# A change to a kernel

A Trainium2 kernel in raw Bass. Each change is traced through the code before it is run; then its result is given, and at the end why.

## The inputs

From the reference program:

~~~python
D_MODEL = 1024
BATCH = 1
SEQ = 256
DEPTH = 1
HEAD_DIM = 64
DIFF_HEADS = 4
DIFF_V_DIM = 2 * HEAD_DIM
DSA_HEADS = 4
DSA_LATENT = 128
DSA_V_DIM = 64
IDX_HEADS = 8
IDX_DIM = 32
DSA_TOPK_MAX = 256
MOBA_HEADS = 4
MOBA_BLOCK = 256
MOBA_TOPK_MAX = 3
N_BUCKETS = 32
MAX_DISTANCE = 128
N_BIAS_HEADS = DIFF_HEADS + DSA_HEADS + MOBA_HEADS
D_FF = 4 * D_MODEL
Q_BLOCK = 128
MOBA_Q_CHUNK = 32
EPS = 1e-6
A_Q = DIFF_HEADS * 2 * HEAD_DIM
A_K = DIFF_HEADS * 2 * HEAD_DIM
A_V = DIFF_HEADS * DIFF_V_DIM
B_Q = DSA_HEADS * DSA_LATENT
B_KV = DSA_LATENT
B_IQ = IDX_HEADS * IDX_DIM
B_IK = IDX_DIM
B_IW = IDX_HEADS
C_QKV = MOBA_HEADS * HEAD_DIM
G_COLS = 3 * D_MODEL
SPLIT_SIZES = (A_Q, A_K, A_V, B_Q, B_KV, B_IQ, B_IK, B_IW, C_QKV, C_QKV, C_QKV, G_COLS)
IN_COLS = A_Q + A_K + A_V + B_Q + B_KV + B_IQ + B_IK + B_IW + 3 * C_QKV + G_COLS
DEPTH_2 = 2
EXPAND = 2
D_MIX = EXPAND * D_MODEL
D_CONV = D_MIX // 2
D_RET = D_MIX - D_CONV
CONV_GROUPS = 8
CONV_K = 3
RET_HEADS = 8
def setup_inputs(seed=0):
    out = dict(first_inputs(seed))
    for name, value in second_inputs(seed + 1).items():
        if name != "x":
            out[name + "_2"] = value
    return out
def setup_inputs(seed=0):
    import zlib
    import numpy as np
    out = dict(_drawn_inputs(seed))
    spreads = {}
    factors = {'gate_b': 8.0, 'diff_subln': 3.589, 'dsa_kv_norm': 5.648}
    for name, (base, spread) in spreads.items():
        noise = np.random.default_rng([zlib.crc32(name.encode()), seed]).standard_normal(out[name].shape)
        drawn = base * np.exp(spread * noise) if base else spread * noise
        out[name] = __import__('jax').numpy.asarray(drawn.astype(out[name].dtype))
    for name, factor in factors.items():
        out[name] = (out[name] * factor).astype(out[name].dtype)
    return out
~~~

## The kernel

This version passes the check below. Parts that the changes do not touch are left out, as marked.

~~~python
import math
from contextlib import ExitStack
import numpy as np
import concourse.bass as bass
from concourse import mybir
F32 = mybir.dt.float32
F32R = mybir.dt.float32r
I32 = mybir.dt.int32
ALU = mybir.AluOpType
ACT = mybir.ActivationFunctionType
AX = mybir.AxisListType
P = 128
D = 1024
T = 256
KC = D // P
QT = T // P
HD = 64
NH = 4
LAYERS = 2
RH = 8
TOPK = 64
EPS = 1e-6
NEG = -1.0e30
TAKEN = -3.0e38
# ... lines 25 to 50 left out
for _name, _n in (("c", 8), ("ada_b", 48), ("norm_mix", 8), ("gate_b", 24), ("subln", 1), ("kv_norm", 1),
# ... lines 52 to 57 left out
class Chain:
    def __init__(self, eng, sem):
        self.eng, self.sem, self.n, self.g, self.per, self.start = eng, sem, 0, None, 0, 0
    def __call__(self, ins):
        self.n += 1
        ins.then_inc(self.sem, 1)
        self.eng.wait_ge(self.sem, lin(self.g, self.per, self.n))
# ... lines 65 to 70 left out
def build(nc, xT, weights, ada, cols, dl, relb, onehot, ident_d, flip_d, cmask_d, decay, positions, w_uv, out):
    with ExitStack() as ctx:
        _build(nc, ctx, xT, weights, ada, cols, dl, relb, onehot, ident_d, flip_d, cmask_d, decay, positions, w_uv, out)
def _build(nc, ctx, xT, weights, ada, cols, dl, relb, onehot, ident_d, flip_d, cmask_d, decay, positions, w_uv, out):
    def tile_in(stack, name, shape, dt=F32):
        return stack.enter_context(nc.sbuf_tensor(name, shape, dt))
    def keep(name, shape, dt=F32):
        return tile_in(ctx, name, shape, dt)
# ... lines 79 to 84 stand in the diff
    w_hi = keep("w_hi", [P, SLOTS, KC * P], F32R)
    w_lo = keep("w_lo", [P, SLOTS, KC * P], F32R)
    vec = keep("vec", [P, N_COLS])
    mod = keep("mod", [P, 6, KC])
    ident = keep("ident", [P, P])
    ones = keep("ones", [P, P])
    flip = keep("flip", [P, P])
# ... lines 92 to 95 left out
    subln = keep("subln", [P, 1])
# ... lines 97 to 101 left out
    with ExitStack() as early:
        prob = tile_in(early, "prob", [P, 4, 3 * P])
    sq = keep("sq", [P, 2, 2, T])
    acc = keep("acc", [P, 2, T])
    ph1 = ExitStack()
    p1 = lambda name, shape, dt=F32: tile_in(ph1, name, shape, dt)
    ada_raw = p1("ada_raw", [P, 2, 2 * D])
    ada_acc = p1("ada_acc", [P, D])
    v_tok = p1("v_tok", [P, NH, QT, P])
    cv_tok = p1("cv_tok", [P, 2, QT, P])
    stA = ExitStack()
    pA = lambda name, shape, dt=F32: tile_in(stA, name, shape, dt)
    iwf = pA("iwf", [8, T])
    iw = pA("iw", [P, QT, 8])
    iqT = pA("iqT", [P, 2, T])
    ikT = pA("ikT", [P, T])
# ... lines 118 to 124 stand in the diff
    kvT = p1("kvT", [P, T])
    kv_tok = p1("kv_tok", [P, QT, P])
    o_mid = p1("o_mid", [P, T])
    bqT = p1("bqT", [P, NH, T])
    ob_hi = p1("ob_hi", [P, 2, T], F32R)
    ob_lo = p1("ob_lo", [P, 2, T], F32R)
    oc_hi = p1("oc_hi", [P, 2, T], F32R)
    oc_lo = p1("oc_lo", [P, 2, T], F32R)
# ... lines 133 to 138 stand in the diff
    ckT = pB("ckT", [P, 2, T])
    vf = pB("vf", [P, 2, T])
    score = pB("score", [P, 3 * P])
    top8 = pB("top8", [P, 8])
    o_raw = pB("o_raw", [P, NH, T])
    cmask = pB("cmask", [P, T])
    probT = pB("probT", [P, 2, 3 * P])
    o_var = pB("o_var", [P, NH, T])
# ... lines 147 to 151 left out
    stC = ExitStack()
    pC = lambda name, shape, dt=F32: tile_in(stC, name, shape, dt)
    oa_hi = pC("oa_hi", [P, NH, T], F32R)
    oa_lo = pC("oa_lo", [P, NH, T], F32R)
    merged = pC("merged", [P, KC, T])
    part = pC("part", [P, 2, T])
    m_hi = pC("m_hi", [P, KC, T], F32R)
    m_lo = pC("m_lo", [P, KC, T], F32R)
    stC.close()
# ... lines 161 to 168 stand in the diff
    hot = p0("hot", [N_BUCKETS + 1, 3 * P])
    tab_s = p0("tab_s", [12, 3 * P])
    pos_i = p0("pos_i", [P, T], I32)
# ... lines 172 to 178 stand in the diff
    pad3 = p2("pad3", [P, 5, D])
    h_hi = p2("h_hi", [P, 32, T], F32R)
    h_lo = p2("h_lo", [P, 32, T], F32R)
# ... lines 182 to 184 left out
    ph3 = ExitStack()
    p3 = lambda name, shape, dt=F32: tile_in(ph3, name, shape, dt)
# ... lines 187 to 197 left out
    vtr = p3("vtr", [P, 2, QT, P])
# ... lines 199 to 206 left out
    tab_d = nc.dram_tensor("tab_scratch", [12, 3 * P], F32, kind="Internal").ap()
    mm = [ctx.enter_context(nc.psum_tensor(f"mm{i}", [P, 512], F32)) for i in range(4)]
    ps_s = [ctx.enter_context(nc.psum_tensor(f"ps_s{i}", [P, 512], F32)) for i in range(2)]
    ps_t = ctx.enter_context(nc.psum_tensor("ps_t", [P, 512], F32))
# ... lines 211 to 217 stand in the diff
        s_done s_taken max_ready exp_ready p_ready t_done pt_ready o_done o_taken vt_done vt_ready
        uv_done uv_taken osq_ready ostat_done ovar_ready orstd_ready ofin_ready oah_ready oal_ready
        obh_ready
        m_ready mh_ready ml_ready sq_ready
        hh_ready hl_ready x_final
        rot_ready rv_tr rv_ready rs_done rs_taken ro_done ret_taken retsq_ready th_ready
        rstat_done rvar_ready rrstd_ready yr_ready yrh_ready mixr_ready yc_ready ych_ready mixc_ready
        start_in ada_used och_ready sq_used rms2_ready rstd2_ready x_new""".split()
# ... lines 226 to 232 stand in the diff
    for h in range(NH):
        for m in range(2):
            maps.append(("a", h, m))
# ... lines 236 to 251 stand in the diff
        sp.dma_start(x[:, :, :], xT).then_inc(S["x_in"], 16)
        def load(g, p):
            src = weights[p] if g is None else weights[bass.ds(g * 4 + p, 1)].rearrange("o p n -> p (o n)")
# ... lines 255 to 261 left out
            sp.dma_start(raw[:, p % RAW_PAIRS, 0:width], src[:, 0:width]).then_inc(raw_in[p % RAW_PAIRS], 16)
        for n in range(8):
            ada_load(sp, n)
# ... lines 265 to 277 left out
    def _(pool):
# ... lines 279 to 297 left out
    def _(pe):
        def unit(g, c, o, rhs_hi, rhs_lo, ready=None, parts=1, first=True, last=True, turn=(8, 2)):
# ... lines 300 to 304 left out
            for q in range(parts):
# ... lines 306 to 308 left out
                for k in range(per):
# ... lines 310 to 312 left out
                    dst = mm[oo % 4][:, 0:T]
# ... lines 314 to 316 left out
                    nc.tensor.matmul(dst, wh, rhs_hi(k), start=a, stop=False)
                    nc.tensor.matmul(dst, wh, rhs_lo(k), start=False, stop=False)
                    i = nc.tensor.matmul(dst, wl, rhs_hi(k), start=False, stop=b)
# ... lines 320 to 333 left out
        for k in range(KC):
            i = nc.tensor.matmul(ps_o[:, 0:T], ones[:, :], x_sq[:, k, :], start=k == 0, stop=k == KC - 1)
        i.then_inc(S["stat_done"], 1)
        def mod_columns(m, n):
            pe.wait_ge(S["ada_used"], KC * (n + 1))
            t_wait("mod_ready", n + 1)
            for j in range(KC):
# ... lines 341 to 346 stand in the diff
            pe.wait_ge(taken[C_IW % 4], 1)
            t_wait("iw_ready", 1)
# ... lines 349 to 361 stand in the diff
                for c in (C_IQ, C_IQ + 1, C_IK):
                    pe.wait_ge(taken[c % 4], c // 4 + 1)
            if n >= 2:
                pe.wait_ge(S["relu_ready"], n - 1)
            else:
                pe.wait_ge(S["bias_ready"], 6)
            nk = P * (t + 1)
            for half in range(2):
                i = nc.tensor.matmul(ps_s[n % 2][:, half * T:half * T + nk],
                                     iqT[32 * hh:32 * hh + 32, half, t * P:(t + 1) * P],
                                     ikT[32 * hh:32 * hh + 32, 0:nk], start=True, stop=True)
            i.then_inc(S["idx_done"], 1)
# ... lines 374 to 378 left out
        def kv_transpose():
            pe.wait_ge(S["kvT_ready"], 1)
            t_wait("kv_tok_ready", 1)
            for t in range(QT):
                i = nc.tensor.transpose(ps_t[:, t * P:(t + 1) * P], kvT[:, t * P:(t + 1) * P], ident[:, :])
            i.then_inc(S["kv_tr"], 1)
        vt_users = [("kv", 0)] + [("a", h) for h in range(NH)] + [("c", j) for j in range(2)]
        def v_transpose(n):
            kind, h = vt_users[n]
            c = C_A + 3 * h + 2 if kind == "a" else C_C + 3 * h + 2
            pe.wait_ge(taken[c % 4], c // 4 + 1)
            t_wait("vt_ready", n)
            for t in range(QT):
                i = nc.tensor.transpose(ps_t[:, t * P:(t + 1) * P], vf[:, n % 2, t * P:(t + 1) * P], ident[:, :])
            i.then_inc(S["vt_done"], 1)
        def q_and_k(r, m):
            kind, h = heads[r]
# ... lines 396 to 401 left out
        def scores(r):
            kind, h = heads[r]
            last_c = {"a": C_A + 3 * h + 1, "b": C_BQ + h, "c": C_C + 3 * (h // 2) + 1}[kind]
            for c in (last_c - 1, last_c):
                pe.wait_ge(taken[c % 4], c // 4 + 1)
            if r == 0:
                pe.wait_ge(S["relu_ready"], 8)
            for e, m in enumerate(maps_of[r]):
                q, k = q_and_k(r, e)
                if m >= 2:
                    pe.wait_ge(S["s_taken"], m - 1)
                bank = ps_s[m % 2]
                nc.tensor.matmul(bank[:, 0:T], q[:, P:T], k, start=True, stop=True)
                nc.tensor.matmul(bank[:, T:T + P], q[:, 0:P], k[:, 0:P], start=True, stop=True)\
                    .then_inc(S["s_done"], 1)
        def prob_transpose(r):
            pe.wait_ge(S["p_ready"], r + 1)
            t_wait("pt_ready", r + 1)
            pm = prob[:, maps_of[r][-1] % 4, :]
            nc.tensor.transpose(ps_t[:, 0:P], pm[:, T:T + P], ident[:, :])
            nc.tensor.transpose(ps_t[:, P:T], pm[:, 0:P], ident[:, :])
            nc.tensor.transpose(ps_t[:, T:T + P], pm[:, P:T], ident[:, :]).then_inc(S["t_done"], 1)
        def outputs(r):
            kind, h = heads[r]
            pe.wait_ge(S["pt_ready"], r + 1)
            o_wait("o_taken", r + 1)
            pt = probT[:, r % 2, :]
            if kind == "a":
                v, dst = v_tok[:, h, :, :], ps_o[:, 0:T]
            elif kind == "b":
                v, dst = kv_tok[:, :, :], ps_o[:, 0:T]
            else:
                e = h % 2
                v, dst = cv_tok[:, h // 2, :, e * HD:(e + 1) * HD], ps_o[e * HD:(e + 1) * HD, 0:T]
            nc.tensor.matmul(dst, v[:, 0, :], pt[:, 0:T], start=True, stop=False)
            nc.tensor.matmul(dst[:, P:T], v[:, 1, :], pt[:, T:T + P], start=False, stop=True)\
                .then_inc(S["o_done"], 1)
        def up_values(h):
            pe.wait_ge(S["o_taken"], NH + h + 1)
            t_wait("uv_taken", h + 1)
            dst = ps_t[HD * (h % 2):HD * (h % 2) + HD, 0:T]
            nc.tensor.matmul(dst, wuv[:, h, :], o_mid[:, :], start=True, stop=True).then_inc(S["uv_done"], 1)
        def subln_stat(h):
            pe.wait_ge(S["osq_ready"], h + 1)
            o_wait("ovar_ready", h + 1)
            nc.tensor.matmul(ps_o[:, 0:T], ones[:, :], o_var[:, h, :], start=True, stop=True)\
# ... lines 448 to 452 left out
        uh = lambda k: u_hi[:, k, :]
        ul = lambda k: u_lo[:, k, :]
        for c in range(N_QKV + N_GATE):
# ... lines 456 to 485 stand in the diff
                subln_stat(SUB_AT[c])
        o = O_BR
        for n, (kind, q) in enumerate(BR_UNITS):
            src_hi, src_lo = {"a": (oa_hi, oa_lo), "b": (ob_hi, ob_lo), "c": (oc_hi, oc_lo)}[kind]
            if n == 0:
                pe.wait_ge(S["oal_ready"], NH)
            if kind == "b":
                pe.wait_ge(S["uv_taken"], NH)
# ... lines 494 to 501 left out
        def norm_stat(n, two=False):
# ... lines 503 to 506 left out
            i.then_inc(S["stat_done"], 1)
# ... lines 508 to 587 left out
    def _(act):
        own = Chain(act, S["act_own"])
        A = nc.scalar.activation
        def high(g, c):
# ... lines 592 to 597 left out
            A(w_hi[:, c % SLOTS, :], r, ACT.Copy).then_inc(S["hi_ready"], 1)
        act.dma_start(relb_s[:, :], relb).then_inc(S["start_in"], 16)
        act.dma_start(hot[:, :], onehot).then_inc(S["start_in"], 16)
        act.dma_start(dlb[:, :], bass.AP(dl.tensor, 0, [[0, P], [1, 4 * HD]])).then_inc(S["start_in"], 16)
        act.dma_start(pos_i[:, :], bass.AP(positions.tensor, 0, [[0, P], [1, T]])).then_inc(S["start_in"], 16)
        act.dma_start(ident[:, :], ident_d).then_inc(S["start_in"], 16)
        act.dma_start(flip[:, :], flip_d).then_inc(S["start_in"], 16)
# ... lines 605 to 611 left out
        A(x_sq[:, :, :], x[:, :, :], ACT.Square).then_inc(S["x_squared"], 1)
# ... lines 613 to 616 left out
        A(tab_s[:, :], ps_t[0:12, 0:3 * P], ACT.Copy).then_inc(S["tab_evac"], 1)
        act.wait_ge(S["tab_evac"], 1)
        act.dma_start(tab_d, tab_s[:, :]).then_inc(S["tab_out"], 16)
        def root(n):
            act.wait_ge(S["var_ready"], n + 1)
            w = 2 if n == 2 else 1
            A(rstd[:, 0:w, :], var[:, 0:w, :], ACT.Sqrt).then_inc(S["rstd_ready"], 1)
        def make_u_hi(m, shift):
            for k in range(KC):
                act.wait_ge(S["t_ready"], KC * m + k + 1)
                if shift is None:
                    A(u_hi[:, k, :], t_u[:, k % 2, :], ACT.Copy).then_inc(S["uhi_ready"], 1)
# ... lines 629 to 641 stand in the diff
        def take(c, dst, w=P):
            A(dst, mm[c % 4][0:w, 0:T], ACT.Copy).then_inc(taken[c % 4], 1)
        def qkv_evac(c):
# ... lines 645 to 667 left out
            else:
                j, e = (c - C_C) // 3, (c - C_C) % 3
                if e == 2:
                    n = 1 + NH + j
                    act.wait_ge(S["vt_done"], n - 2)
# ... lines 673 to 682 stand in the diff
        def act_relu(n):
            t = n // 4
            act.wait_ge(S["idx_done"], n + 1)
            if n >= 2:
                act.wait_ge(S["idx_used"], n - 1)
            nk = P * (t + 1)
            src = ps_s[n % 2][:, :].rearrange("p (e k) -> p e k", e=2)[:, :, 0:nk]
            dst = relu_s[:, n % 2, :].rearrange("p (e k) -> p e k", e=2)[:, :, 0:nk]
            A(dst, src, ACT.Relu).then_inc(S["relu_ready"], 1)
        def act_kv_tok():
            act.wait_ge(S["kv_tr"], 1)
            A(kv_tok[:, :, :], ps_t[:, 0:T], ACT.Copy).then_inc(S["kv_tok_ready"], 1)
        def act_vt(n):
            kind, h = ("a", n - 1) if n <= NH else ("c", n - 1 - NH)
            act.wait_ge(S["vt_done"], n)
            A(v_tok[:, h, :, :] if kind == "a" else cv_tok[:, h, :, :], ps_t[:, 0:T], ACT.Copy)\
                .then_inc(S["vt_ready"], 1)
        def act_exp(m):
            act.wait_ge(S["max_ready"], m + 1)
            p = prob[:, m % 4, :]
            own(A(p[:, 0:T], p[:, 0:T], ACT.Exp, bias=nmax[:, m, 0:1], accum_out=psum_[:, m, 0:1]))
            A(p[:, T:T + P], p[:, T:T + P], ACT.Exp, bias=nmax[:, m, 1:2], accum_out=psum_[:, m, 1:2])\
                .then_inc(S["exp_ready"], 1)
        def act_pt(r):
            act.wait_ge(S["t_done"], r + 1)
            if r >= 2:
                act.wait_ge(S["o_done"], r - 1)
            A(probT[:, r % 2, :], ps_t[:, 0:3 * P], ACT.Copy).then_inc(S["pt_ready"], 1)
        def act_o(r):
            kind, h = heads[r]
            act.wait_ge(S["o_done"], r + 1)
            if kind == "a":
                A(o_raw[:, h, :], ps_o[:, 0:T], ACT.Copy).then_inc(S["o_taken"], 1)
                act.wait_ge(S["o_taken"], r + 1)
                A(o_var[:, h, :], o_raw[:, h, :], ACT.Square).then_inc(S["osq_ready"], 1)
            elif kind == "b":
                if h:
                    act.wait_ge(S["uv_done"], h)
                A(o_mid[:, :], ps_o[:, 0:T], ACT.Copy).then_inc(S["o_taken"], 1)
            else:
                e = h % 2
                A(oc_hi[e * HD:(e + 1) * HD, h // 2, :], ps_o[e * HD:(e + 1) * HD, 0:T], ACT.Copy)\
                    .then_inc(S["och_ready"], 1)
        def act_uv(h):
            e = h % 2
            act.wait_ge(S["uv_done"], h + 1)
            A(ob_hi[e * HD:(e + 1) * HD, h // 2, :], ps_t[e * HD:(e + 1) * HD, 0:T], ACT.Copy)\
                .then_inc(S["obh_ready"], 1)
        def act_gate(c):
# ... lines 732 to 779 stand in the diff
            if kind == "c":
                for j in range(4 * q, 4 * q + 4):
                    act.wait_ge(S["m_ready"], j + 1)
                    A(m_hi[:, j, :], merged[:, j, :], ACT.Copy, scale=0.5).then_inc(S["mh_ready"], 1)
        def square_x(n, j, src, scale=None):
# ... lines 785 to 787 left out
            if scale is None:
                A(sq[:, k % 2, 0, :], src, ACT.Square).then_inc(S["sq_ready"], 1)
            else:
                own(A(sq[:, k % 2, 0, :], src, ACT.Square))
                A(sq[:, k % 2, 1, :], src, ACT.Square, scale=scale).then_inc(S["sq_ready"], 1)
# ... lines 793 to 798 left out
        root(1)
        make_u_hi(1, 3)
        def up_turn(g, base):
            for i in range(8):
# ... lines 803 to 809 left out
                dst = h_hi[:, f, :] if g is None else h_hi[:, bass.ds(g * 8 + f, 1), :][:, 0, :]
                A(dst, relu_h[:, f % 2, :], ACT.Square).then_inc(S["hh_ready"], 1)
                if g is None and i in (2, 4):
                    ada_load(act, 21 + i // 2)
# ... lines 814 to 818 left out
        act.wait_ge(S["mod_ready"], 6)
# ... lines 820 to 830 left out
        A(rstd[:, 1, :], var[:, 1, :], ACT.Sqrt).then_inc(S["rstd2_ready"], 1)
        make_u_hi(2, None)
        for l in range(LAYERS):
# ... lines 834 to 836 left out
            def a_turn(g, n0):
# ... lines 838 to 840 left out
                def v_copy(i, h):
                    if hb + h >= 2:
                        act.wait_ge(S["rv_tr"], lin(g, 2, hb + h - 1))
                    A(vfr[:, h, :], mm[(o0 + i) % 4][:, 0:T], ACT.Copy).then_inc(taken[(o0 + i) % 4], 1)
                def vt_copy(h):
# ... lines 846 to 848 left out
                    A(vtr[:, h, :, :], ps_t[:, 0:T], ACT.Copy).then_inc(S["rv_ready"], 1)
# ... lines 850 to 852 left out
                def o_copy(h):
                    act.wait_ge(S["ro_done"], lin(g, 2, hb + h + 1))
                    n = 2 * n0 + h
                    dst = ret[:, n, :] if g is None else ret[:, bass.ds(g * 2 + n, 1), :][:, 0, :]
                    ds2 = ret_sq[:, n, :] if g is None else ret_sq[:, bass.ds(g * 2 + n, 1), :][:, 0, :]
                    A(dst, ps_o[:, 0:T], ACT.Copy).then_inc(S["ret_taken"], 1)
                    act.wait_ge(S["ret_taken"], lin(g, 2, hb + h + 1))
                    A(ds2, dst, ACT.Square).then_inc(S["retsq_ready"], 1)
# ... lines 861 to 879 left out
            for n in range(4):
                act.wait_ge(S["rvar_ready"], 4 * l + n + 1)
                A(ret_sq[:, 2 * n:2 * n + 2, :], ret_sq[:, 2 * n:2 * n + 2, :], ACT.Sqrt).then_inc(S["rrstd_ready"], 1)
            def b_turn(g):
                c0, o0 = uA + 32, oA + 32
                for e in range(2):
                    for i in range(4):
# ... lines 887 to 889 left out
                        if i == 0:
                            act.wait_ge(taken[(o + 1) % 4], lin(g, 2, (o + 1) // 4 - 1))
                            A(cc[:, e, :], mm[o % 4][:, 0:T], ACT.Copy).then_inc(taken[o % 4], 1)
# ... lines 893 to 896 left out
                        if i == 1:
                            act.wait_ge(S["yr_ready"], lin(g, 2, 8 * l + e + 1))
                            dst = mix_hi[:, bass.ds(g * 2 + KC + e, 1), :][:, 0, :]
                            A(dst, qr[:, e, :], ACT.Copy, scale=0.5).then_inc(S["yrh_ready"], 1)
                        if i == 3:
                            act.wait_ge(S["yc_ready"], lin(g, 2, 8 * l + e + 1))
                            dst = mix_hi[:, bass.ds(g * 2 + e, 1), :][:, 0, :]
                            A(dst, cy[:, e, :], ACT.Copy, scale=0.5).then_inc(S["ych_ready"], 1)
            with act.Fori(0, 4) as g:
                b_turn(g)
            for j in range(KC):
                for q in range(2):
                    c = uA + 64 + 2 * j + q
                    act.wait_ge(S["unit_done"], c + 1)
                    if q == 1:
                        o = oA + 64 + j
                        A(o_out[:, j, :], mm[o % 4][:, 0:T], ACT.Copy).then_inc(taken[o % 4], 1)
# ... lines 914 to 924 left out
    def _(dve):
        own = Chain(dve, S["dve_own"])
        V = nc.vector
        def low(g, c):
# ... lines 929 to 935 left out
            V.tensor_tensor(w_lo[:, s, :], r, w_hi[:, s, :].bitcast(F32), ALU.subtract).then_inc(S["lo_dve"], 4)
# ... lines 937 to 947 left out
        own(V.tensor_scalar(turns[:, :, :], turns[:, :, :], big, None, ALU.subtract))
# ... lines 949 to 956 left out
        own(V.tensor_tensor(lam[:, 4:5], lam[:, 3:4], lam[:, 2:3], ALU.subtract))
        own(V.tensor_scalar(lam[:, 5:6], lam[:, 4:5], LAM_INIT, None, ALU.subtract))
        own(V.tensor_scalar(half_gb[:, :], vec[:, COLS["gate_b"]:COLS["gate_b"] + 24], 0.5, None, ALU.mult))
        own(V.tensor_scalar(subln[:, :], col("subln"), 1.0 - LAM_INIT, None, ALU.mult))
# ... lines 961 to 968 stand in the diff
                ins = V.tensor_scalar(ada_acc[:, :], src, cond[:, k:k + 1], None, ALU.mult)
            else:
                ins = V.scalar_tensor_tensor(ada_acc[:, :], src, cond[:, k:k + 1], ada_acc[:, :], ALU.mult, ALU.add)
            ins.then_inc(S["ada_used"], 1)
            dve.wait_ge(S["ada_used"], a + 1)
        def mod_take(m):
            dve.wait_ge(S["mod_done"], m + 1)
            V.tensor_tensor(mod[:, m, :], ps_t[:, 496:504], vec[:, COLS["ada_b"] + KC * m:COLS["ada_b"] + KC * (m + 1)],
                            ALU.add).then_inc(S["mod_ready"], 1)
        def variance(n, bank):
            w = 2 if n == 2 else 1
            dve.wait_ge(S["stat_done"], n + 1)
            own(V.tensor_scalar(var[:, 0:w, :], bank[:, 0:w * T].rearrange("p (a t) -> p a t", a=w), 1.0 / D, EPS if w == 1 else 0.0, ALU.mult, ALU.add))
# ... lines 982 to 986 left out
        def make_u(m, scale, r, shift):
            def lo(k):
                dve.wait_ge(S["uhi_ready"], KC * m + k + 1)
                hi = u_hi[:, k, :].bitcast(F32)
                if shift is None:
                    V.tensor_tensor(u_lo[:, k, :], t_u[:, k % 2, :], hi, ALU.subtract).then_inc(S["ulo_ready"], 1)
                else:
                    V.scalar_tensor_tensor(u_lo[:, k, :], t_u[:, k % 2, :], mod[:, shift, k:k + 1], hi,
                                           ALU.add, ALU.subtract).then_inc(S["ulo_ready"], 1)
# ... lines 996 to 1014 left out
        dve.wait_ge(S["mod_ready"], 2)
# ... lines 1016 to 1022 left out
        def idx_add(n):
            t, hh = n // 4, n % 4
            dve.wait_ge(S["relu_ready"], n + 1)
            if n == 0:
                dve.wait_ge(S["iw_ready"], 1)
            nk = P * (t + 1)
            dst = score_tile(t)
            for e in range(2):
                src = relu_s[:, n % 2, e * T:e * T + nk]
                prev = dst if (hh or e) else (cmask[:, :] if t else cmask[:, P:T])
                ins = V.scalar_tensor_tensor(dst, src, iw[:, t, hh + 4 * e:hh + 4 * e + 1], prev, ALU.mult, ALU.add)
                if e == 0:
                    own(ins)
                else:
                    ins.then_inc(S["idx_used"], 1)
                    dve.wait_ge(S["idx_used"], n + 1)
        def topk_round(t):
            dst = score_tile(t)
            own(V.max(top8[:, :], dst))
            own(V.match_replace(dst, top8[:, :], dst, TAKEN))
        def kv_norm_var():
            dve.wait_ge(S["kv_stat"], 1)
            own(V.tensor_scalar(var[:, 1, :], ps_o[:, 0:T], 1.0 / P, EPS, ALU.mult, ALU.add))
            V.reciprocal(var[:, 1, :], var[:, 1, :]).then_inc(S["kv_var"], 1)
        def kv_norm():
            dve.wait_ge(S["kv_rstd"], 1)
            V.scalar_tensor_tensor(kvT[:, :], kvf[:, :], col("kv_norm"), rstd[:, 1, :], ALU.mult, ALU.mult)\
                .then_inc(S["kvT_ready"], 1)
        SCALE = {"a": HD ** -0.5, "b": P ** -0.5, "c": HD ** -0.5}
        BIAS = {"a": 0, "b": NH, "c": 2 * NH}
        def logits(m):
            kind, h, _ = maps[m]
            r = heads.index((kind, h))
            dve.wait_ge(S["s_done"], m + 1)
            if m == 0:
                dve.wait_ge(S["bias_ready"], 6)
            if m >= 4:
                dve.wait_ge(S["t_done"], heads.index(maps[m - 4][:2]) + 1)
            p, b, ps = prob[:, m % 4, :], bias[:, BIAS[kind] + h, :], ps_s[m % 2]
            own(V.scalar_tensor_tensor(p[:, 0:T], ps[:, 0:T], SCALE[kind], b, ALU.mult, ALU.add))
            V.scalar_tensor_tensor(p[:, T:T + P], ps[:, T:T + P], SCALE[kind], b[:, P:T], ALU.mult, ALU.add)\
                .then_inc(S["s_taken"], 1)
            dve.wait_ge(S["s_taken"], m + 1)
            if kind == "b":
                own(V.tensor_tensor(p, p, score[:, :], ALU.add))
            own(V.tensor_reduce(nmax[:, m, 0:1], p[:, 0:T], AX.X, ALU.max, negate=True))
            V.tensor_reduce(nmax[:, m, 1:2], p[:, T:T + P], AX.X, ALU.max, negate=True).then_inc(S["max_ready"], 1)
        def normalise(r):
            ms = maps_of[r]
            m = ms[-1]
            dve.wait_ge(S["exp_ready"], m + 1)
            for q in ms:
                own(V.reciprocal(rsum[:, q, :], psum_[:, q, :]))
            p = prob[:, m % 4, :]
            if len(ms) == 1:
                own(V.tensor_scalar(p[:, 0:T], p[:, 0:T], rsum[:, m, 0:1], None, ALU.mult))
                V.tensor_scalar(p[:, T:T + P], p[:, T:T + P], rsum[:, m, 1:2], None, ALU.mult)\
                    .then_inc(S["p_ready"], 1)
                return
            p0 = prob[:, ms[0] % 4, :]
            own(V.tensor_scalar(lnorm[:, r, :], rsum[:, m, :], lam[:, 5:6], None, ALU.mult))
            own(V.tensor_scalar(p[:, 0:T], p[:, 0:T], lnorm[:, r, 0:1], None, ALU.mult))
            own(V.tensor_scalar(p[:, T:T + P], p[:, T:T + P], lnorm[:, r, 1:2], None, ALU.mult))
            own(V.scalar_tensor_tensor(p[:, 0:T], p0[:, 0:T], rsum[:, ms[0], 0:1], p[:, 0:T], ALU.mult, ALU.add))
            V.scalar_tensor_tensor(p[:, T:T + P], p0[:, T:T + P], rsum[:, ms[0], 1:2], p[:, T:T + P],
                                   ALU.mult, ALU.add).then_inc(S["p_ready"], 1)
        def sub_var(h):
            dve.wait_ge(S["ostat_done"], h + 1)
            own(V.tensor_scalar(o_var[:, h, :], ps_o[:, 0:T], 1.0 / P, EPS, ALU.mult, ALU.add))
            V.reciprocal(o_var[:, h, :], o_var[:, h, :]).then_inc(S["ovar_ready"], 1)
        def c_low(h):
            e = h % 2
            s = slice(e * HD, (e + 1) * HD)
            dve.wait_ge(S["och_ready"], h + 1)
            V.tensor_tensor(oc_lo[s, h // 2, :], ps_o[s, 0:T], oc_hi[s, h // 2, :].bitcast(F32), ALU.subtract)\
                .then_inc(S["o_taken"], 1)
        def b_low(h):
            e = h % 2
            s = slice(e * HD, (e + 1) * HD)
# ... lines 1102 to 1151 stand in the diff
        parts_seen = 0
        for n, (kind, q) in enumerate(BR_UNITS):
            parts = 2 if kind == "a" else 4
# ... lines 1155 to 1176 left out
            if kind == "c":
                for j in range(4 * q, 4 * q + 4):
                    dve.wait_ge(S["mh_ready"], j + 1)
                    V.scalar_tensor_tensor(m_lo[:, j, :], merged[:, j, :], 0.5, m_hi[:, j, :].bitcast(F32),
                                           ALU.mult, ALU.subtract).then_inc(S["ml_ready"], 1)
# ... lines 1182 to 1221 left out
        dve.wait_ge(S["mod_ready"], 6)
# ... lines 1223 to 1245 left out
        for l in range(LAYERS):
# ... lines 1247 to 1249 left out
            def a_turn(g, n0):
                c0, o0, hb = uA + 8 * n0, oA + 8 * n0, H + 2 * n0
                def rotate(i, h, dst):
# ... lines 1253 to 1260 left out
                    V.tensor_tensor(dst, rt1[:, :], rt2[:, :], ALU.add).then_inc(S["rot_ready"], 1)
                    n = 2 * (hb + h) + (2 if dst_is_k[0] else 1)
                    dve.wait_ge(S["rot_ready"], lin(g, 4, n))
                def decayed(h):
# ... lines 1265 to 1269 left out
                    V.tensor_tensor(sdec[:, h, :], ps_s[h][:, 0:3 * P], d, ALU.mult).then_inc(S["rs_taken"], 1)
                def silu_z(i, h):
                    n = 2 * n0 + h
                    dst = zsil[:, n, :] if g is None else zsil[:, bass.ds(g * 2 + n, 1), :][:, 0, :]
# ... lines 1274 to 1303 left out
            def b_turn(g):
                c0, o0 = uA + 32, oA + 32
                row = lambda t, off: t[:, bass.ds(g * 2 + off, 1), :][:, 0, :]
                for e in range(2):
                    wcol = lambda tap: vec[:, bass.ds(g * 2 + (COLS["conv"] + 24 * l + 8 * tap + e), 1)]
                    for i in range(4):
# ... lines 1310 to 1340 left out
                        if i == 3:
                            dve.wait_ge(S["ych_ready"], lin(g, 2, 8 * l + e + 1))
                            V.scalar_tensor_tensor(row(mix_lo, e), cy[:, e, :], 0.5, row(mix_hi, e).bitcast(F32),
                                                   ALU.mult, ALU.subtract).then_inc(S["mixc_ready"], 1)
# ... lines 1345 to 1367 left out
                    add_square(n_out + 1, j - 1)
            if not last:
                add_square(n_out + 1, KC - 1)
# ... lines 1371 to 1380 stand in the diff
_rest = 2 * math.pi
for _bits in (8, 11, 24):
    _q = 2.0 ** (math.floor(math.log2(_rest)) + 1 - _bits)
# ... lines 1384 to 1391 left out
def _stream(w_in, w_br_a, w_br_b, w_br_c, w_o, w_ff1, w_ff2, w_in_2, w_out_2):
# ... lines 1393 to 1396 left out
    for h in range(NH):
# ... lines 1398 to 1401 left out
    for kind, q in BR_UNITS:
# ... lines 1403 to 1408 left out
    f = [_units(w_ff2[q * D:(q + 1) * D]) for q in range(4)]
    parts.append(np.stack(f, axis=1).reshape(4 * KC, P, KC * P))
    for l in range(LAYERS):
        m = _units(w_in_2[l]).reshape(8, KC, P, KC * P)
        c_b, c_c, c_x, c_z, r_q, r_k, r_v, r_z = m
        heads = [(r_q, 0), (r_k, 0), (r_v, 0), (r_q, 1), (r_k, 1), (r_v, 1), (r_z, 0), (r_z, 1)]
# ... lines 1415 to 1474 left out
~~~

## The check

Each version is built for the chip and then run in the instruction-level simulator with its race detector on. The run must end, and the outputs must be finite and agree with the reference within bounds. A version can fail by a data race, a semaphore race, a deadlock, NaN or inf, wrong values, a read of memory that it has not written, or a refusal by the build. The simulator fills memory that was never written with NaN and refuses most reads of bytes that still belong to an earlier tile.

## Change 1, to the kernel above

~~~diff
--- before.py
+++ after.py
@@ -79,6 +79,8 @@
     def sem(name):
         return ctx.enter_context(nc.semaphore(name))
     x = keep("x", [P, KC, T])
+    with ExitStack() as early:
+        bias_rev = tile_in(early, "bias_rev", [P, 12, T])
     u_hi = keep("u_hi", [P, KC, T], F32R)
     u_lo = keep("u_lo", [P, KC, T], F32R)
     raw = keep("raw", [P, RAW_PAIRS, 2 * KC * P])
@@ -118,7 +120,6 @@
     relu_s = pA("relu_s", [P, 2, 2 * T])
     kvf = pA("kvf", [P, T])
     kv_sq = pA("kv_sq", [P, T])
-    bias_rev = pA("bias_rev", [P, 12, T])
     stA.close()
     gates = p1("gates", [P, 24, T])
     wuv = p1("wuv", [P, NH, HD])
@@ -133,6 +134,8 @@
     stB = ExitStack()
     pB = lambda name, shape, dt=F32: tile_in(stB, name, shape, dt)
     bias = pB("bias", [P, 12, T])
+    with ExitStack() as early:
+        x_sq = tile_in(early, "x_sq", [P, KC, T])
     aqT = pB("aqT", [P, 2, T])
     akT = pB("akT", [P, 2, T])
     cqT = pB("cqT", [P, 2, T])
@@ -161,8 +164,8 @@
     ph1.close()
     st0 = ExitStack()
     p0 = lambda name, shape, dt=F32: tile_in(st0, name, shape, dt)
-    ada_more = p0("ada_pad", [P, 2, 2 * D])
-    pad2 = p0("pad2", [P, D])
+    p0("pad_ada", [P, 5 * D])
+    ada_more = p0("ada_more", [P, 2, 2 * D])
     dlb = p0("dlb", [P, 4 * HD])
     dlp = p0("dlp", [P, 2 * HD])
     relb_s = p0("relb_s", [N_BUCKETS + 1, 12])
@@ -172,7 +175,6 @@
     pos_f = p0("pos_f", [P, T])
     ang = p0("ang", [P, 2, T])
     turns = p0("turns", [P, 2, T])
-    x_sq = p0("x_sq", [P, KC, T])
     st0.close()
     ph2 = ExitStack()
     p2 = lambda name, shape, dt=F32: tile_in(ph2, name, shape, dt)
@@ -211,7 +213,7 @@
     ps_o = ctx.enter_context(nc.psum_tensor("ps_o", [P, 512], F32))
     names = """raw_in0 raw_in1 raw_in2 raw_in3 small_in x_in tab_out bias_in flip_done bias_ready decay_in stored
         hi_ready lo_pool lo_dve unit_done part_done taken0 taken1 taken2 taken3
-        ada_in0 ada_in1 mod_done mod_ready
+        ada_in0 ada_in1 ada_in2 ada_in3 mod_done mod_ready
         ones_ready act_own dve_own start_act start_dve tab_done tab_evac
         x_squared stat_done var_ready rstd_ready t_ready uhi_ready ulo_ready
         iw_tr iw_ready idx_done relu_ready idx_used kv_squared kv_stat kv_var kv_rstd kvT_ready kv_tr kv_tok_ready
@@ -226,7 +228,7 @@
     S = {n: sem(n) for n in names}
     raw_in = [S[f"raw_in{i}"] for i in range(RAW_PAIRS)]
     taken = [S[f"taken{i}"] for i in range(4)]
-    ada_in = [S["ada_in0"], S["ada_in1"]]
+    ada_in = [S[f"ada_in{i}"] for i in range(4)]
     def col(name, i=0):
         return vec[:, COLS[name] + i:COLS[name] + i + 1]
     maps = []
@@ -236,16 +238,27 @@
     maps += [("b", h, 0) for h in range(NH)] + [("c", h, 0) for h in range(NH)]
     heads = [("a", h) for h in range(NH)] + [("b", h) for h in range(NH)] + [("c", h) for h in range(NH)]
     maps_of = {r: [i for i, m in enumerate(maps) if m[:2] == heads[r]] for r in range(12)}
-    s_at = {r: 11 + 3 * r for r in range(4)} | {4: 23, 5: 26, 6: 29, 7: 32, 8: 35, 9: 37, 10: 39, 11: 41}
-    t_at = {r: s_at[r] + 2 for r in range(12)}
-    o_at = {r: s_at[r] + 3 for r in range(12)}
-    MOD_AT = {8: 2, 16: 3, 24: 4}
-    SUB_AT = {16 + 3 * h: h for h in range(NH)}
+    s_at = {12 + 3 * r: r for r in range(12)}
+    exp_at = {c + 1: r for c, r in s_at.items()}
+    norm_at = {c + 2: r for c, r in s_at.items()}
+    t_at = {c + 3: r for c, r in s_at.items()}
+    o_at = {c + 4: r for c, r in s_at.items()}
+    SUB_AT = {17 + 3 * h: h for h in range(NH)}
+    UV_AT = {29 + 3 * h: h for h in range(NH)}
+    VT_AT = {13 + 3 * h: 1 + h for h in range(NH)} | {25: 5, 28: 6}
+    ADA_AT = 26
+    MOD_AT = {ADA_AT + KC * (m - 1): m for m in (2, 3, 4)}
+    ROOT_AT, FIN_AT, OAH_AT, OAL_AT = 30, 31, 35, 37
     block = ctx.enter_context(nc.Block())
+    def ada_slot(n):
+        if n < 8:
+            return (ada_raw if n % 4 < 2 else ada_more)[:, n % 2, :], n % 4, n // 4 + 1
+        return ada_raw[:, n % 2, :], n % 2, n // 2 - 1
     def ada_load(eng, n):
-        if n >= 2:
-            eng.wait_ge(S["ada_used"], 2 * n - 2)
-        eng.dma_start(ada_raw[:, n % 2, :], ada[n]).then_inc(ada_in[n % 2], 16)
+        dst, q, _ = ada_slot(n)
+        if n >= 4:
+            eng.wait_ge(S["ada_used"], 2 * n - (6 if n < 8 else 2))
+        eng.dma_start(dst, ada[n]).then_inc(ada_in[q], 16)
     @block.sync
     def _(sp):
         sp.dma_start(vec[:, :], cols).then_inc(S["small_in"], 16)
@@ -341,6 +354,13 @@
                 i = nc.tensor.matmul(ps_t[:, 496 + j:497 + j], ada_acc[:, j * P:(j + 1) * P], ones[:, 0:1],
                                      start=True, stop=True)
             i.then_inc(S["mod_done"], 1)
+        for n in range(6):
+            if n == 0:
+                pe.wait_ge(S["bias_in"], 16)
+            if n >= 2:
+                pe.wait_ge(S["bias_ready"], n - 1)
+            nc.tensor.matmul(ps_s[n % 2][:, :], flip[:, :], bias_rev[:, 2 * n:2 * n + 2, :], start=True, stop=True)\
+                .then_inc(S["flip_done"], 1)
         mod_columns(0, 0)
         mod_columns(1, 1)
         def iw_transpose():
@@ -349,13 +369,6 @@
             for t in range(QT):
                 i = nc.tensor.transpose(ps_t[:, 8 * t:8 * t + 8], iwf[:, t * P:(t + 1) * P], ident[0:8, 0:8])
             i.then_inc(S["iw_tr"], 1)
-        def bias_flip(n):
-            if n == 0:
-                pe.wait_ge(S["bias_in"], 16)
-            if n >= 2:
-                pe.wait_ge(S["bias_ready"], n - 1)
-            nc.tensor.matmul(ps_s[n % 2][:, :], flip[:, :], bias_rev[:, 2 * n:2 * n + 2, :], start=True, stop=True)\
-                .then_inc(S["flip_done"], 1)
         def index_scores(n):
             t, hh = n // 4, n % 4
             if n == 0:
@@ -456,30 +469,22 @@
             unit(None, c, c, uh, ul, ready=u_ready(0) if c == 0 else None)
             if c == 1:
                 iw_transpose()
-            if 1 <= c <= 3:
-                bias_flip(2 * c - 2)
-                bias_flip(2 * c - 1)
-            if 4 <= c <= 7:
-                index_scores(2 * (c - 4))
-                index_scores(2 * (c - 4) + 1)
+            if 4 <= c <= 11:
+                index_scores(c - 4)
             if c == 5:
                 kv_stat()
             if c == 9:
                 kv_transpose()
-            for n, cn in VT_AT.items():
-                if cn == c:
-                    v_transpose(n)
+            if c in VT_AT:
+                v_transpose(VT_AT[c])
             if c in MOD_AT:
                 mod_columns(MOD_AT[c], MOD_AT[c])
-            for r in range(12):
-                if s_at[r] == c:
-                    scores(r)
-            for r in range(12):
-                if o_at[r] == c:
-                    outputs(r)
-            for r in range(12):
-                if t_at[r] == c:
-                    prob_transpose(r)
+            if c in s_at:
+                scores(s_at[c])
+            if c in o_at:
+                outputs(o_at[c])
+            if c in t_at:
+                prob_transpose(t_at[c])
             if c in UV_AT:
                 up_values(UV_AT[c])
             if c in SUB_AT:
@@ -629,13 +634,16 @@
                 else:
                     A(u_hi[:, k, :], t_u[:, k % 2, :], ACT.Identity, bias=mod[:, shift, k:k + 1])\
                         .then_inc(S["uhi_ready"], 1)
+        act.wait_ge(S["tab_out"], 16)
+        act.dma_start(bias_rev[:, :, :], bass.AP(tab_d.tensor, 0, [[1, P], [3 * P, 12], [1, T]]))\
+            .then_inc(S["bias_in"], 16)
+        root(0)
+        for n in range(6):
+            act.wait_ge(S["flip_done"], n + 1)
+            A(bias[:, 2 * n:2 * n + 2, :], ps_s[n % 2][:, :].rearrange("p (h k) -> p h k", h=2), ACT.Copy)\
+                .then_inc(S["bias_ready"], 1)
         for c in range(SLOTS):
             high(None, c)
-        root(0)
-        act.wait_ge(S["tab_out"], 16)
-        act.wait_ge(S["stat_done"], 1)
-        act.dma_start(bias_rev[:, :, :], bass.AP(tab_d.tensor, 0, [[1, P], [3 * P, 12], [1, T]]))\
-            .then_inc(S["bias_in"], 16)
         ada_load(act, 8)
         ada_load(act, 9)
         make_u_hi(0, 0)
@@ -673,10 +681,6 @@
                     take(c, vf[:, n % 2, :])
                 else:
                     take(c, (cqT, ckT)[e][:, j, :])
-        def act_bias(n):
-            act.wait_ge(S["flip_done"], n + 1)
-            A(bias[:, 2 * n:2 * n + 2, :], ps_s[n % 2][:, :].rearrange("p (h k) -> p h k", h=2), ACT.Copy)\
-                .then_inc(S["bias_ready"], 1)
         def act_iw():
             act.wait_ge(S["iw_tr"], 1)
             A(iw[:, :, :], ps_t[:, 0:16], ACT.Copy).then_inc(S["iw_ready"], 1)
@@ -732,48 +736,39 @@
             j = c - N_QKV
             A(gates[:, j, :], mm[c % 4][:, 0:T], ACT.Tanh, scale=0.5, bias=half_gb[:, j:j + 1])\
                 .then_inc(taken[c % 4], 1)
-        kv_root_at = 6
-        next_ada = 10
         for c in range(N_QKV + N_GATE):
             act.wait_ge(S["unit_done"], c + 1)
             (qkv_evac if c < N_QKV else act_gate)(c)
             high(None, c + SLOTS)
-            if c % 2 == 0 and next_ada < 20 and c >= 2:
-                ada_load(act, next_ada)
-                next_ada += 1
-            if c - 1 == 1:
+            if c % 2 == 0 and 10 <= (c - 8) // 2 < 20:
+                ada_load(act, (c - 8) // 2)
+            if c == 1:
                 act_iw()
-            if 1 <= c - 1 <= 3:
-                act_bias(2 * c - 4)
-                act_bias(2 * c - 3)
-            if 4 <= c - 1 <= 7:
-                act_relu(2 * (c - 5))
-                act_relu(2 * (c - 5) + 1)
-            if c == kv_root_at + 1:
+            if 4 <= c <= 11:
+                act_relu(c - 4)
+            if c == 6:
                 act.wait_ge(S["kv_var"], 1)
                 A(rstd[:, 1, :], var[:, 1, :], ACT.Sqrt).then_inc(S["kv_rstd"], 1)
-            if c - 1 == 9:
+            if c == 9:
                 act_kv_tok()
-            for n, cn in VT_AT.items():
-                if cn == c - 1:
-                    act_vt(n)
-            for r in range(12):
-                if o_at[r] == c - 1:
-                    act_o(r)
-            for r in range(12):
-                if t_at[r] == c - 1:
-                    act_pt(r)
-            if c - 1 in UV_AT:
-                act_uv(UV_AT[c - 1])
-            for r in range(12):
-                if s_at[r] == c - 1:
-                    for m in maps_of[r]:
-                        act_exp(m)
-        act.wait_ge(S["ovar_ready"], NH)
-        A(o_var[:, :, :], o_var[:, :, :], ACT.Sqrt).then_inc(S["orstd_ready"], 1)
-        for h in range(NH):
-            act.wait_ge(S["ofin_ready"], h + 1)
-            A(oa_hi[:, h, :], o_raw[:, h, :], ACT.Copy).then_inc(S["oah_ready"], 1)
+            if c in exp_at:
+                for m in maps_of[exp_at[c]]:
+                    act_exp(m)
+            if c in VT_AT:
+                act_vt(VT_AT[c])
+            if c in o_at:
+                act_o(o_at[c])
+            if c in t_at:
+                act_pt(t_at[c])
+            if c in UV_AT:
+                act_uv(UV_AT[c])
+            if c == ROOT_AT:
+                act.wait_ge(S["ovar_ready"], NH)
+                A(o_var[:, :, :], o_var[:, :, :], ACT.Sqrt).then_inc(S["orstd_ready"], 1)
+            if OAH_AT <= c < OAH_AT + NH:
+                h = c - OAH_AT
+                act.wait_ge(S["ofin_ready"], h + 1)
+                A(oa_hi[:, h, :], o_raw[:, h, :], ACT.Copy).then_inc(S["oah_ready"], 1)
         for n, (kind, q) in enumerate(BR_UNITS):
             act.wait_ge(S["unit_done"], U_BR + n + 1)
             high(None, U_BR + n + SLOTS)
@@ -961,8 +956,9 @@
         def ada_step(a):
             part_, k = a // KC, a % KC
             n = a // 2
-            dve.wait_ge(ada_in[n % 2], 16 * (n // 2 + 1))
-            src = ada_raw[:, n % 2, (a % 2) * D:(a % 2 + 1) * D]
+            slot, q, seen = ada_slot(n)
+            dve.wait_ge(ada_in[q], 16 * seen)
+            src = slot[:, (a % 2) * D:(a % 2 + 1) * D]
             if k == 0:
                 if part_:
                     dve.wait_ge(S["mod_done"], part_)
@@ -1102,50 +1098,47 @@
             dve.wait_ge(S["obh_ready"], h + 1)
             V.tensor_tensor(ob_lo[s, h // 2, :], ps_t[s, 0:T], ob_hi[s, h // 2, :].bitcast(F32), ALU.subtract)\
                 .then_inc(S["uv_taken"], 1)
-        rounds = [(t, n) for n in range(TOPK // 8) for t in range(QT)]
-        ada_at = 2 * KC
         for c in range(N_QKV + N_GATE):
             dve.wait_ge(S["unit_done"], c + 1)
+            if c == 5:
+                kv_norm_var()
+            if c == 7:
+                kv_norm()
+            if 5 <= c <= 12:
+                idx_add(c - 5)
+            if 9 <= c < 13:
+                topk_round(0)
+                topk_round(0)
+            if 13 <= c < 21:
+                topk_round(1)
+            if c == 21:
+                own(V.tensor_scalar(score[:, :], score[:, :], TAKEN / 2, NEG, ALU.is_gt, ALU.mult))
+            if c in norm_at:
+                normalise(norm_at[c])
+            if c in s_at:
+                for m in maps_of[s_at[c]]:
+                    logits(m)
+            if c in o_at and heads[o_at[c]][0] == "c":
+                c_low(heads[o_at[c]][1])
+            if c in UV_AT:
+                b_low(UV_AT[c])
+            if c in SUB_AT:
+                sub_var(SUB_AT[c])
             low(None, c + SLOTS)
-            if c < 3 * KC:
-                ada_step(ada_at)
-                ada_at += 1
+            if 0 <= c - ADA_AT < 3 * KC:
+                ada_step(2 * KC + c - ADA_AT)
             if c in MOD_AT:
                 mod_take(MOD_AT[c])
-            if c - 1 == 5:
-                kv_norm_var()
-            if c == kv_norm_step:
-                kv_norm()
-            if 4 <= c - 1 <= 7:
-                idx_add(2 * (c - 5))
-                idx_add(2 * (c - 5) + 1)
-            if c >= 9 and rounds:
-                for _ in range(2):
-                    topk_round(rounds.pop(0)[0])
-                if not rounds:
-                    own(V.tensor_scalar(score[:, :], score[:, :], TAKEN / 2, NEG, ALU.is_gt, ALU.mult))
-            for r in range(12):
-                if s_at[r] == c - 1:
-                    for m in maps_of[r]:
-                        logits(m)
-            for r in range(12):
-                if o_at[r] == c - 1 and heads[r][0] == "c":
-                    c_low(heads[r][1])
-            if c - 1 in UV_AT:
-                b_low(UV_AT[c - 1])
-            if c - 1 in SUB_AT:
-                sub_var(SUB_AT[c - 1])
-            for r in range(12):
-                if s_at[r] == c - 2:
-                    normalise(r)
-        dve.wait_ge(S["orstd_ready"], 1)
-        for h in range(NH):
-            V.scalar_tensor_tensor(o_raw[:, h, :], o_raw[:, h, :], subln[:, 0:1], o_var[:, h, :], ALU.mult, ALU.mult)\
-                .then_inc(S["ofin_ready"], 1)
-        for h in range(NH):
-            dve.wait_ge(S["oah_ready"], h + 1)
-            V.tensor_tensor(oa_lo[:, h, :], o_raw[:, h, :], oa_hi[:, h, :].bitcast(F32), ALU.subtract)\
-                .then_inc(S["oal_ready"], 1)
+            if FIN_AT <= c < FIN_AT + NH:
+                h = c - FIN_AT
+                dve.wait_ge(S["orstd_ready"], 1)
+                V.scalar_tensor_tensor(o_raw[:, h, :], o_raw[:, h, :], subln[:, 0:1], o_var[:, h, :], ALU.mult, ALU.mult)\
+                    .then_inc(S["ofin_ready"], 1)
+            if OAL_AT <= c < OAL_AT + NH:
+                h = c - OAL_AT
+                dve.wait_ge(S["oah_ready"], h + 1)
+                V.tensor_tensor(oa_lo[:, h, :], o_raw[:, h, :], oa_hi[:, h, :].bitcast(F32), ALU.subtract)\
+                    .then_inc(S["oal_ready"], 1)
         own(V.scalar_tensor_tensor(a_mix[:, 1, :], mod[:, 4, :], 1.0, vec[:, COLS["norm_mlp"]:COLS["norm_mlp"] + KC],
                                    ALU.add, ALU.mult))
         o = O_BR
@@ -1371,10 +1364,7 @@
                 variance(n_out + 1, ps_o)
                 dve.wait_ge(S["rstd_ready"], n_out + 2)
                 make_u(3 + l, lambda k: col("pre", KC * (l + 1) + k), rstd[:, 0, :], None)
-BR_UNITS = [("a", 0), ("a", 1), ("b", 0), ("c", 0), ("a", 2), ("a", 3), ("b", 1), ("c", 1)]
-VT_AT = {1 + h: 12 + 3 * h for h in range(NH)} | {5: 26, 6: 29}
-UV_AT = {27 + 3 * h: h for h in range(NH)}
-kv_norm_step = 8
+BR_UNITS = [("a", 0), ("a", 1), ("b", 0), ("a", 2), ("c", 0), ("a", 3), ("b", 1), ("c", 1)]
 SQ_BASE = {1: 0, 2: KC, 3: 2 * KC, 4: 3 * KC, 5: 4 * KC}
 ZU = [0, 16]
 TWO_PI_PARTS = []
~~~

### Trace

1. The hunks in order.
- `bias_rev` (12 x 256 x 4 = 12288 B) leaves `stA` and lies under `u_hi` and half of `u_lo`.
- `x_sq` (8192 B) leaves `st0` and lies under `aqT, akT, cqT, ckT`.
- `ada_more` becomes a real buffer behind a 20480 B pad.
- `ada_in` gets four semaphores, with `ada_slot` and new waits in `ada_load`.
- The tables `s_at`, `exp_at`, `norm_at`, `t_at`, `o_at`, `SUB_AT`, `UV_AT`, `VT_AT`, `MOD_AT` and `ROOT_AT` to `OAL_AT` are new.
- PE: six flips on `ps_s` move ahead of `mod_columns(0, 0)`, and index scores run one per unit.
- ACT: the bias DMA, `root(0)` and bias copies precede `high`; the loop is reordered; `o_var`/`oa_hi` work enters it.
- DVE: `ada_step` uses `ada_slot`; top-k, `low`, `ada_step`, `mod_take` and the `oa_lo` work are reordered; the blocks after the loop vanish.
- `BR_UNITS` is reordered.

2. `bias_rev` under `u_hi`. Can `u_hi` be written while a flip still reads? ACT waits `flip_done` up to 6 in its copies before it reaches `make_u_hi(0, 0)`, and DVE writes `u_lo` only after `uhi_ready`. Both are ordered. The DMA writes all 12288 B after `tab_out` 16, and PE waits `bias_in` 16.

3. `x_sq` under `aqT` to `ckT`: 4 x 2048 = 8192 B, an exact cover. The stat matmuls read it on PE before unit 0, and ACT writes those tiles only after `unit_done`. Nothing overlaps in time.

4. `ada_more`. `ada_raw` plus `ada_acc` is 16384 + 4096 = 20480 B, equal to the pad, so it lies over `v_tok`, `cv_tok` and `stA`. Those are written after unit 0, and `mod_columns(1, 1)` waits `ada_used` 16 first, which covers steps 0 to 15 (n = 0..7). The smaller `st0` tiles behind it end near 47.7 KB, inside `gates`, which spans 26624 to 51200 and is written from the gate units on.

5. `ada_slot` counts. n=4 reuses n=0's slot and waits `ada_used` 2; n=7 waits 8, after steps 6 and 7. n=8 waits 14 while n=4's steps 8, 9 need only 10. Queue 0 receives n = 0, 4, 8, 10, so `seen` is 1, 2, 3, 4, which matches `n // 4 + 1` for n < 8 and `n // 2 - 1` from n = 8. For n=10, ACT loads at c=28 and waits 18; DVE runs steps 16, 17 at c=26, 27. For n=19, c=46 waits 36, and step 35 runs at c=45. These close.

6. Does startup deadlock? PE flip 2 waits `bias_ready` 1; ACT reaches that copy after `root(0)`, which needs DVE's `variance(0)`. If DVE ran `ada_step(8)` (waiting `mod_done` 1, now behind the flips) or an initial `low` ahead of that variance, there would be a cycle. Those DVE lines are left out, so this stays open and is not counted as a fault.

7. Index path. PE does `index_scores(c - 4)` at c=4..11 and ACT relu at the same c. DVE does `idx_add` at c=5..12. Relu n waits `idx_used` n-1, given by DVE at c-1. Tile 0 is complete at c=8 before `topk_round(0)` at 9; tile 1 at c=12 before 13. Eight rounds each, then the mask at 21 before the first "b" logits at 24.

8. Attention path, r=0: scores 12, logits 12, exp 13, normalise 14, transpose 15, output 16, stat 17. Each consumer's iteration is not earlier than its producer's. r=4: logits at 24 for m=8 wait `t_done` 3, which PE gives at 21. r=11: scores 45, outputs 49. `low` now follows DVE's waits, but those need only PE and ACT work at c or earlier. The evacuation lines for `aqT` are left out; the old offsets suggest head 0's q and k at units 9 and 10, so scores at 12 follow them.

9. `oa_hi` moves into the loop and, if `stC` starts at `stB`'s base, lies on bias heads 0 to 3; `oa_lo` lies on 4 to 7. The "a" logits end at c=21 and "b" at c=33. ACT writes `oa_hi` at c=35 after `ofin_ready`, which DVE gives after its "a" logits; DVE writes `oa_lo` from c=37 after waiting its own `s_taken`. The reuse holds. Root at 30 needs `ovar_ready` 4, given at 26.

10. `ps_t` around the mod columns. At c=42 PE runs `mod_columns(3, 3)`, `scores(10)`, `outputs`, then `prob_transpose(9)`. DVE gets `s_done` and `mod_done` before that transpose, so `mod_take(3)` can run. At c=42 step 32 waits `mod_done` 4, which is that same call. No cycle.

11. The last trip. `MOD_AT = {ADA_AT + KC * (m - 1): m for m in (2, 3, 4)}` gives 34, 42 and 50. The QKV units are 1+2+1+1+4+12+6 = 27, with 24 gates, so the loop ends at c=50. On DVE at c=50, `0 <= c - ADA_AT < 3 * KC` is 24 < 24, false, so no step; then `mod_take(4)`. FIN (31..34) and OAL (37..40) are past. The old blocks after the loop, with `dve.wait_ge(S["orstd_ready"], 1)` and the `oah_ready` waits, are removed.

12. What follows `mod_take(4)`? Its body waits `mod_done` 5, then writes `mod[:, 4, :]` with `.then_inc(S["mod_ready"], 1)`. It has no wait on its own result, unlike `ada_step`, which ends in `dve.wait_ge(S["ada_used"], a + 1)`. The next DVE instruction is `own(V.scalar_tensor_tensor(a_mix[:, 1, :], mod[:, 4, :], 1.0, ...`. That reads the bytes just written, and the wait of `own` comes after this read.

13. Could queue order close it? The Trainium skill, on VectorE, says that the pipeline drain does not make a read-after-write on the same engine safe without a semaphore; stale values were measured. Previously `mod_take(4)` ran at c=24 with dozens of waited DVE operations before this read. The visible `dve.wait_ge(S["mod_ready"], 6)` stands later. Nothing orders the write and the read.

14. `BR_UNITS`: a0, a1, b0 precede c0, so outputs 0 to 3 have all three parts; a2, a3, b1 precede c1. The body of the merge is partly left out.

15. Weighing. The unordered pair on `mod[:, 4, :]` is present on every schedule: adjacent DVE instructions, write then read, no wait between. The startup cycle is only possible and rests on unseen lines. The forecast is that the race detector reports a data race on `mod` between `mod_take(4)` and the `a_mix` instruction.

Verdict before the run: it fails with a data race (chance of passing: 8 in 100).

### Result

The version failed with a data race.

~~~text
RaceCondition: Single-core race (core 0)
READ(mod) without proper synchronization with prior op WRITE(mod) which is DVE instruction #294, but this READ is only synchronized with DVE instructions through #293.
Prior Instruction I-8449 : DVE TensorTensor wait:S[mod_done]>=5 out=[dt.float32@mod_set+32:[[48, 128], [1, 8]]] in=[dt.float32@ps_t_set+496:[[512, 128], [1, 8]], dt.float32@vec_set+40:[[188, 128], [1, 8]]] op=AluOpType.add  update:S[mod_ready]++1
Current Instruction I-8450 : DVE TensorScalarPtr out=[dt.float32@a_mix_set+8:[[16, 128], [1, 8]]] in=[dt.float32@mod_set+32:[[48, 128], [1, 8]], 1, dt.float32@vec_set+90:[[188, 128], [1, 8]]] op0=AluOpType.add reverse0=False op1=AluOpType.mult reverse1=False apply_transpose=False is_tensor_scalar_addr=False is_scalar_tensor_tensor=True is_tensor_tensor_scan=False negate_second_output=False  update:S[dve_own]++1
~~~

## Trying a fix

Step 12 found it: `mod_take(4)` is DVE write #294 (I-8449, `S[mod_ready]++1`), and the `a_mix` read I-8450 is synchronized only through #293. The repair tried here supplies a DVE wait for `mod_ready` 5 before that read; no other printed place shows the slip.

~~~diff
--- before.py
+++ after.py
@@ -1140,4 +1140,5 @@
                 V.tensor_tensor(oa_lo[:, h, :], o_raw[:, h, :], oa_hi[:, h, :].bitcast(F32), ALU.subtract)\
                     .then_inc(S["oal_ready"], 1)
+        dve.wait_ge(S["mod_ready"], 5)
         own(V.scalar_tensor_tensor(a_mix[:, 1, :], mod[:, 4, :], 1.0, vec[:, COLS["norm_mlp"]:COLS["norm_mlp"] + KC],
                                    ALU.add, ALU.mult))
~~~

Calls 0 to 4 of `mod_take` each add one to `mod_ready`, so count 5 is reached exactly when the write to `mod[:, 4, :]` completes. The wait follows that instruction on DVE, and call 5 comes later, so it brings no cycle. The run had passed startup and the loop on DVE. The remaining risk is a second fault in the reordered `BR_UNITS` or the partly hidden merge, which should be small. Chance of passing: 85 in 100.

The patched version passed the check.

The run confirms that waiting for `mod_ready` 5 before the `a_mix` read removes the fault in the simulator; the patched version was not run on a chip. It cures it, and no part of the change is taken back. A wait for `m + 1` at the end of `mod_take` would also serve. That calls 0, 1 and 5 keep the count rests on left-out lines.

## Why change 1 failed

The VectorE page of the Trainium skill decides it: queue order and the drain do not make a same-engine read-after-write safe. In the passing kernel the take came at c = 24, and DVE operations waited on later, in the loop and in the removed `oah_ready` block, stood between. A chip would likely be harmed: the page measured stale reads on trn2 for back-to-back DVE operations; this exact pair was not run there.

The trace in hindsight. The forecast was right, and by the real cause: steps 11 to 13 decide the case and hold.

Step 10 is false in "`scores(10)`, `outputs`, then `prob_transpose(9)`": `o_at` holds 16, 19, ..., 40, 43, 46, 49, so no `outputs` runs at c = 42. Its conclusion does not depend on that.

Step 6 left a startup cycle open because DVE lines are left out; the patched version, with that startup order unchanged, ran to its end, so none exists in the simulator. Steps 8, 9 and 14 also leaned on left-out lines (the evacuations, the base of `stC`, the merge body); the same pass reports no fault there.

To carry over. When a rescheduled loop moves a write to its last trip, find the first reader after the loop on the same engine and check that a wait on the completion of that write, or of a later compute operation on the same engine, or an explicit drain, stands before the read, especially if the move removed waited work between them.
